# A change to a kernel

A Trainium2 kernel in raw Bass. Each change is traced through the code before it is run; then its result is given, and at the end why.

## The inputs

From the reference program:

~~~python
D_MODEL = 1024
BATCH = 1
SEQ = 128
DEPTH = 2
DEC_BATCH = 1
DEC_SEQ = 512
PAST_LEN = 256
GRID_W = 64
MIX_WIDTH = D_MODEL
ATT_WIDTH = MIX_WIDTH // 2
CONV_WIDTH = MIX_WIDTH - ATT_WIDTH
N_ATT_HEADS = 4
V_HEAD_DIM = ATT_WIDTH // N_ATT_HEADS
QK_HEAD_DIM = V_HEAD_DIM // 2
N_CONV_GROUPS = 8
CONV_K = 3
ROPE_BASE = 10000.0
D_FF = 2816
N_EXPERTS = 8
TOP_K = 2
D_FF_EXPERT = 1408
N_DENSE = (DEPTH + 1) // 2
N_MOE = DEPTH // 2
N_MOD = 6
Q_BLOCK = 128
NORM_EPS = 1e-6
IN_COLS = 3 * ATT_WIDTH + 3 * CONV_WIDTH
kernel_name = 'hybrid_diffattn_shortconv_prefix_dit_step'
_drawn_inputs = setup_inputs
def setup_inputs(seed: int = 0) -> dict:
    key = jax.random.key(seed)
    ks = jax.random.split(key, 21)
    f32 = jnp.float32
    def nrm(k, shape, s):
        return jax.random.normal(k, shape, f32) * s
    return {
        'x_prompt': nrm(ks[0], (BATCH, SEQ, D_MODEL), 1.0),
        'x_sample': nrm(ks[1], (DEC_BATCH, DEC_SEQ, D_MODEL), 1.0),
        'cache_k': nrm(ks[2], (DEC_BATCH, DEPTH, PAST_LEN, N_ATT_HEADS, 2, QK_HEAD_DIM), 1.0),
        'cache_v': nrm(ks[3], (DEC_BATCH, DEPTH, PAST_LEN, N_ATT_HEADS, V_HEAD_DIM), 1.0),
        'c': nrm(ks[4], (DEC_BATCH, D_MODEL), 1.0),
        'c_ctx': nrm(ks[5], (D_MODEL,), 1.0),
        'w_ada': nrm(ks[6], (DEPTH, D_MODEL, N_MOD * D_MODEL), 0.5 * D_MODEL ** -0.5),
        'b_ada': nrm(ks[7], (DEPTH, N_MOD * D_MODEL), 0.01),
        'norm_mix_g': 1.0 + nrm(ks[8], (DEPTH, D_MODEL), 0.02),
        'norm_ffn_g': 1.0 + nrm(ks[9], (DEPTH, D_MODEL), 0.02),
        'w_in': nrm(ks[10], (DEPTH, D_MODEL, IN_COLS), D_MODEL ** -0.5),
        'lambda_qk': nrm(ks[11], (DEPTH, 4, QK_HEAD_DIM), 0.1),
        'subln_g': 1.0 + nrm(ks[12], (DEPTH, V_HEAD_DIM), 0.02),
        'conv_w': nrm(ks[13], (DEPTH, CONV_K, CONV_WIDTH), CONV_K ** -0.5),
        'w_out': nrm(ks[14], (DEPTH, MIX_WIDTH, D_MODEL), MIX_WIDTH ** -0.5),
        'w_gu_dense': nrm(ks[15], (N_DENSE, D_MODEL, 2 * D_FF), D_MODEL ** -0.5),
        'w_down_dense': nrm(ks[16], (N_DENSE, D_FF, D_MODEL), D_FF ** -0.5),
        'w_router': nrm(ks[17], (N_MOE, D_MODEL, N_EXPERTS), D_MODEL ** -0.5),
        'w_gu_moe': nrm(ks[18], (N_MOE, N_EXPERTS, D_MODEL, 2 * D_FF_EXPERT), D_MODEL ** -0.5),
        'w_down_moe': nrm(ks[19], (N_MOE, N_EXPERTS, D_FF_EXPERT, D_MODEL), D_FF_EXPERT ** -0.5),
        'final_g': 1.0 + nrm(ks[20], (D_MODEL,), 0.02),
    }
def setup_inputs(seed=0):
    import zlib
    import numpy as np
    out = dict(_drawn_inputs(seed))
    spreads = {}
    factors = {'norm_mix_g': 2.804,
     'norm_ffn_g': 3.576,
     'subln_g': 24.885,
     'final_g': 8.812,
     'cache_k': 8.0,
     'cache_v': 8.0}
    for name, (base, spread) in spreads.items():
        noise = np.random.default_rng([zlib.crc32(name.encode()), seed]).standard_normal(out[name].shape)
        drawn = base * np.exp(spread * noise) if base else spread * noise
        out[name] = __import__('jax').numpy.asarray(drawn.astype(out[name].dtype))
    for name, factor in factors.items():
        out[name] = (out[name] * factor).astype(out[name].dtype)
    return out
~~~

## The kernel

This version passes the check below. Parts that the changes do not touch are left out, as marked.

~~~python
from contextlib import ExitStack
import concourse.bass as bass
from concourse import mybir
P = 128
D = 1024
KB = D // P
CTX, LAT, PAST = 128, 512, 256
T = CTX + LAT
HALF = T // 2
TT = T // P
NKEY = LAT + PAST
KCOLS = T + PAST
KT = KCOLS // P
LAYERS = 2
HEADS, QK, VH = 4, 64, 128
CONV_BLOCKS = 4
EXPERTS = 8
CAP = 208
ROUNDS = -(-T // CAP)
ST = -(-CAP // P)
ROWS = [min(P, CAP - P * _i) for _i in range(ST)]
FF = 1408
FB = FF // P
EPS = 1e-6
CHUNK = 8 * P
RAW, SPLIT = 6, 3
ADA_CH, IN_CH, OUT_CH, UNIT_CH = 48, 24, 8, 33
LAM_INIT = [0.8 - 0.6 * 2.718281828459045 ** (-0.3 * l) for l in range(LAYERS)]
SWAP = [(i + 16) % 32 for i in range(32)]
F32 = mybir.dt.float32
F32R = mybir.dt.float32r
U32 = mybir.dt.uint32
I32 = mybir.dt.int32
ALU = mybir.AluOpType
ACT = mybir.ActivationFunctionType
AX = mybir.AxisListType.X
SEGMENTS = [(0, slice(0, CTX), slice(0, CTX), 0), (0, slice(CTX, HALF), slice(CTX, HALF), 1),
            (1, slice(0, HALF), slice(HALF, T), 1)]
TOKENS_OF = [(slice(0, CTX), 0), (slice(CTX, T), 1)]
def unit_groups():
    groups = []
    for c in range(2 * FB):
        groups.append((c, c, True, True, [(i, i) for i in range(KB)]))
    pieces = [(d, k) for d in range(KB) for k in range(FB)]
    for c in range(FB):
        part = [(i, *pieces[8 * c + i]) for i in range(8)]
        for d in sorted({p[1] for p in part}):
            mine = [(i, k) for i, dd, k in part if dd == d]
            groups.append((2 * FB + c, 2 * FB + d, mine[0][0] == 0, mine[-1][1] == FB - 1, mine))
    return groups
UNIT = unit_groups()
EXPERT = [("gather", i, i, None) for i in range(2)] + [("turn", i, 2 + i, None) for i in range(ST)] \
    + [("scatter", t, 4 + t, None) for t in range(TT)] + [("gu", c, 12 + c, c) for c in range(2 * FB)] \
    + [("down", k, 34, 2 * FB + k) for k in range(FB)]
EXPERT_BLOCKS = 36
EXPERT_OPERANDS = 2 + FB + ST
GENERAL = ROUNDS * EXPERTS
LAST_E = EXPERTS - 1
PRELOAD = RAW + 2
FAR = 65536.0
START = [("idx", 0, 0)] + [("xt", 0, t) for t in range(TT)]
def main_items():
    out = START + [("tr", 0, 0), ("tr", 0, 1)]
    for e in range(EXPERTS):
        for c in range(2 * FB):
            out.append(("gu", e, c))
            if e < LAST_E and c == 13:
                out.append(("idx", e + 1, 0))
            if e == LAST_E and c in (5, 6):
                out.append(("turn", e, c - 5))
        if e < LAST_E:
            out += [("tr", e + 1, 0), ("tr", e + 1, 1)]
        for k in range(FB):
            out.append(("down", e, k))
            if e == LAST_E and k % 2 == 0 and k // 2 < TT:
                out.append(("comb", e, k // 2))
    return out
def main_plan():
    rows, q, g, n = [], 0, 0, 0
    for kind, e, i in main_items():
        if kind == "comb":
            rows.append((kind, e, i, None, None, None))
            continue
        c = n if kind in ("gu", "down") else None
        rows.append((kind, e, i, q, g if kind != "down" else g - (2 if i else 0), c))
        q += 1
        g += (2 if i == 0 else 0) if kind == "down" else 1
        n += c is not None
    return rows, q, g, n
MAIN, MAIN_Q, MAIN_G, MAIN_N = main_plan()
MAIN_REST = MAIN[1:]
LAST_ORDER = [(0, 0), (1, 0), (0, 1), (1, 1), (2, 0), (2, 1), (3, 0), (3, 1), (4, 0), (4, 1)]
LO_BASE = [0]
for _e in range(EXPERTS):
    LO_BASE.append(LO_BASE[-1] + 2 + FB + (2 * ST if _e == LAST_E else 0))
ADA_FIRST = [("rows", 0, 0), ("rows", 0, 1), ("rows", 1, 0), ("turn", 0, 0), ("norm", 0, 0), ("rows", 1, 1),
             ("spread", 0, 0), ("turn", 1, 0)]
ADA_BLOCK = {("rows", 0): 0, ("rows", 1): 1, ("turn", 0): 2, ("turn", 1): 3, ("norm", 0): 4, ("spread", 0): 4}
QUAD = 4
def mingle(items, groups, allowed):
    ada = [("rows", g, q) for g in groups for q in range(2)]
    spots = [i for i in range(len(items)) if allowed(i)]
    at = {}
    for n, row in enumerate(ada):
        i = n * len(spots) // len(ada)
        at.setdefault(spots[i], []).append(("ada",) + row)
        if row[2] == 1:
            at.setdefault(spots[min(i + 1, len(spots) - 1)], []).append(("ada", "turn", row[1], 0))
    out = []
    for i, item in enumerate(items):
        out.append(item)
        out += at.get(i, [])
    return out
DENSE = mingle([("unit", u, i) for u in range(2) for i in range(len(UNIT))], range(5, 9),
               lambda i: i > 1 and i % len(UNIT) < 2 * FB)
IN_KINDS = [("k", j) for j in range(4)] + [("q", j) for j in range(4)] + [("v", j) for j in range(4)] \
    + [("gc", j) for j in range(4)] + [("xin", j) for j in range(4)] + [("gb", j) for j in range(4)]
IN_SEQ = {l: [] for l in range(LAYERS)}
for _c, (_kind, _j) in enumerate(IN_KINDS):
    for _l in range(LAYERS):
        IN_SEQ[_l].append((_kind, _j))
        if _kind == "gc":
            IN_SEQ[_l].append(("turn", _j))
IN_SEQ[0] = mingle(IN_SEQ[0], range(2, 5), lambda i: i > 0)
IN_SEQ[1] = mingle(IN_SEQ[1], range(9, 12), lambda i: i > 0)
def numbered(seq):
    out, c = [], 0
    for item in seq:
        has = item[0] == "unit" and UNIT[item[2]][2] or item[0] not in ("turn", "unit", "ada")
        out.append((item, c if has else None))
        c += has
    return out, c
def blocks_of(seq):
    at, count, out = {}, 0, []
    for item in seq:
        key = item if item[0] == "ada" else (item[1], UNIT[item[2]][1])
        if key not in at:
            at[key] = count
            count += 1
        out.append(at[key])
    return out, count
IN_ITEMS = {l: numbered(IN_SEQ[l]) for l in range(LAYERS)}
DENSE_ITEMS = numbered(DENSE)
DENSE_BLOCKS = blocks_of(DENSE)
PAD = {}
def plan():
    at, n, q, g = {}, 0, 0, 0
    for l in range(LAYERS):
        items, chunks = IN_ITEMS[l]
        steps = [("ada", 0, len(ADA_FIRST), 5)] if l == 0 else []
        steps += [("norm1", 0, 2 * l, l), ("in", chunks, len(items), len(items)),
                 ("sub", 0, HEADS, None), ("out", OUT_CH, OUT_CH, OUT_CH), ("norm2", 0, 2, 1)]
        if l % 2 == 0:
            steps += [("ffn", DENSE_ITEMS[1], len(DENSE), DENSE_BLOCKS[1])]
        else:
            steps += [("route", 0, 3 + TT, 3 + TT),
                      ("ffn", MAIN_N, MAIN_Q, MAIN_G)]
        for name, dn, dq, dg in steps:
            if dg is None:
                dg = (1 - g) % 4
                PAD[l] = dg
            at[l, name] = (n, q, g)
            n, q, g = n + dn, q + dq, g + dg
    return at
AT = plan()
NORM_AT = [(0, ADA_FIRST.index(("norm", 0, 0)), ADA_BLOCK["norm", 0]), AT[0, "norm2"], AT[1, "norm1"],
           AT[1, "norm2"]]
SPREAD_AT = [ADA_FIRST.index(("spread", 0, 0))] + [_at[1] + 1 for _at in NORM_AT[1:]]
ROWS_AT = [AT[0, "ada"][1] + ADA_FIRST.index(("rows", 0, 0))] + [
    AT[_l, _stage][1] + _i for _l, _stage, _seq in ((0, "in", IN_SEQ[0]), (0, "ffn", DENSE), (1, "in", IN_SEQ[1]))
    for _i, _item in enumerate(_seq) if _item[:2] == ("ada", "rows")]
ROWS_FIRST = [AT[0, "ada"][1] + ADA_FIRST.index(("rows", _g, _q)) for _g in range(2) for _q in range(2)]
STEPS = [(h, t, 0, CTX) if t == 0 else (h, t, CTX, NKEY) for h in range(HEADS) for t in range(TT)]
NS = len(STEPS)
def tails(i):
    return sum(nk > 512 for _, _, _, nk in STEPS[:i + 1])
TAILS = tails(NS - 1)
def hybrid_step(nc, xT, condT, ada_w, in_w, out_w, gu_w, down_w, router_w, b_ada, g_mix, g_ffn, g_fin, lam_qk,
                subln, conv_w, kcT, vc, cos, sin, ident, iota, below, moe_down_w, y, newk, newv):
    with ExitStack() as ctx:
        def sb(name, shape, dt=F32, c=ctx):
            return c.enter_context(nc.sbuf_tensor(name, shape, dt))
        def sem(name):
            return ctx.enter_context(nc.semaphore(name))
        x = sb("x", [P, KB, T])
        with ExitStack() as ops:
            a_hi = sb("a_hi", [P, KB, T], F32R, c=ops)
            a_lo = sb("a_lo", [P, KB, T], F32R, c=ops)
        yab = sb("yab", [P, 2, TT, D])
        ht = yab[:, 0]
        raw = sb("raw", [P, RAW, CHUNK])
        w_hi = sb("w_hi", [P, SPLIT, CHUNK], F32R)
        w_lo = sb("w_lo", [P, SPLIT, CHUNK], F32R)
        st = sb("st", [P, 2, T])
        tt = sb("tt", [P, 2, T])
        sq = sb("sq", [P, 2, T])
        ss = sb("ss", [P, T])
        diag = sb("diag", [P, TT, P])
        rms = sb("rms", [P, HEADS, TT])
        eps = sb("eps", [P, 1])
        cos_s = sb("cos_s", [P, LAT])
        sin_s = sb("sin_s", [P, LAT])
        ones = sb("ones", [P, P])
        idn = sb("idn", [P, P])
        cond = sb("cond", [P, KB, 2])
        cs = sb("cs", [P, KB, 32])
        fold = sb("fold", [P, 2])
        bada = sb("bada", [P, LAYERS, 6 * KB])
        mods = sb("mods", [P, LAYERS, 6 * KB, 2])
        gains = sb("gains", [P, LAYERS, 2, KB, 2])
        gmix = sb("gmix", [P, LAYERS, KB])
        gffn = sb("gffn", [P, LAYERS, KB])
        tsum = sb("tsum", [P, TT])
        trms = sb("trms", [P, TT])
        cond_f = sb("cond_f", [P, ST])
        cond_row = sb("cond_row", [P, ST], U32)
        lp = sb("lp", [P, 2 * QK])
        lsum = sb("lsum", [P, LAYERS, 2])
# ... lines 219 to 287 left out
            before = sb("before", [P, TT + 1, EXPERTS], c=moe)
# ... lines 289 to 302 left out
        ps = ctx.enter_context(nc.psum_tensor("ps", [P, 4, 2, 512], F32))
        S = ps[:, 0:3].rearrange("p a b c -> p a (b c)")
        PT = ps[:, 3].rearrange("p b c -> p (b c)")[:, 0:NKEY]
        OT = ps[:, 3, 1, NKEY - 512:512].rearrange("p (a b) -> p a b", a=2)
# ... lines 307 to 320 left out
        ada_full = sem("ada_full")
        pro_full = [sem(f"pro_full{i}") for i in range(3)]
        cs_ready = sem("cs_ready")
        mod_ready = sem("mod_ready")
        x_new = sem("x_new")
        sq_done = sem("sq_done")
        ss_add = sem("ss_add")
        root_done = sem("root_done")
        diag_ready = sem("diag_ready")
        att_sum = sem("att_sum")
        att_ms = sem("att_ms")
        xn_done = sem("xn_done")
        h_done = sem("h_done")
        ahi_done = sem("ahi_done")
        alo_done = sem("alo_done")
        kq_raw = sem("kq_raw")
        kq_ready = sem("kq_ready")
        vt_ready = sem("vt_ready")
        gcx_ready = sem("gcx_ready")
        conv_ready = sem("conv_ready")
        vtok_ready = sem("vtok_ready")
        row_done = sem("row_done")
        lam_sum = sem("lam_sum")
        lam_exp = sem("lam_exp")
        scores_done = sem("scores_done")
        max_done = sem("max_done")
        exp_done = sem("exp_done")
        comb_done = sem("comb_done")
        scores_even = sem("scores_even")
        tr_done = sem("tr_done")
        tr_tail = sem("tr_tail")
        pt_tail = sem("pt_tail")
        pt_ready = sem("pt_ready")
        pv_done = sem("pv_done")
        att_ready = sem("att_ready")
        att_sq = sem("att_sq")
        att_root = sem("att_root")
        att_norm = sem("att_norm")
        silu_done = sem("silu_done")
        gate_sum = sem("gate_sum")
        up_sum = sem("up_sum")
        gate_part = sem("gate_part")
        up_part = sem("up_part")
        t_done = sem("t_done")
        dv_ready = sem("dv_ready")
        ev_ready = sem("ev_ready")
        lgT_ready = sem("lgT_ready")
        mask_ready = sem("mask_ready")
        most_ready = sem("most_ready")
        gates_set = sem("gates_set")
        gates_hi = sem("gates_hi")
        gates_ready = sem("gates_ready")
        ht_done = sem("ht_done")
        ht_out = sem("ht_out")
        tok_set = sem("tok_set")
        tok_hi = sem("tok_hi")
        tok_ready = sem("tok_ready")
        slots_ready = sem("slots_ready")
        gx_in = sem("gx_in")
        ey_ready = sem("ey_ready")
        ey_free = sem("ey_free")
        yg_out = sem("yg_out")
        zeroed = sem("zeroed")
        places_ready = sem("places_ready")
        xt_done = sem("xt_done")
        xt_sum = sem("xt_sum")
        gate_set = sem("gate_set")
        gate_out = sem("gate_out")
        rows_in = sem("rows_in")
        cond_ready = sem("cond_ready")
        gate_of_in = sem("gate_of_in")
        ey_scaled = sem("ey_scaled")
        x_added = sem("x_added")
        row_scaled = sem("row_scaled")
        tsum_done = sem("tsum_done")
        trms_ready = sem("trms_ready")
        early_in = sem("early_in")
        late_rows = sem("late_rows")
        weighed = sem("weighed")
        comb_ready = sem("comb_ready")
        hst_in = [sem(f"hst_in{i}") for i in range(2)]
        hst_hi = sem("hst_hi")
        hst_lo = sem("hst_lo")
        rcol_set = sem("rcol_set")
        rank_moved = sem("rank_moved")
        sel_ready = sem("sel_ready")
        selT_ready = sem("selT_ready")
        gslot_ready = sem("gslot_ready")
        yblk = sem("yblk")
        out_done = sem("out_done")
        k_out = sem("k_out")
        v_out = sem("v_out")
        FC0 = 2 * FB
        h_rows = nc.dram_tensor("h_rows", (T, D), F32, kind="Internal").ap()
        gates_d = nc.dram_tensor("gates_d", (2, D), F32, kind="Internal").ap()
        y_rows = nc.dram_tensor("y_rows", (LAST_E * CAP, D), F32, kind="Internal").ap()
        block = ctx.enter_context(nc.Block())
        count = 0
        operand = {}
        for l in range(LAYERS):
            for what, k in (("h1", KB), ("cat", KB), ("h2", KB), ("act", 2 * FB if l % 2 == 0 else 0)):
                if l % 2 and what == "h2":
                    k = 0
                operand[l, what] = count
                count += k
        @block.sync
        def _(sp):
            def load(n, src, it=0, per=0):
                if n >= RAW:
                    sp.wait_ge(lo_done, n - RAW + 1 + per * it)
                sp.dma_start(raw[:, n % RAW, :], src).then_inc(raw_full[n % RAW], 16)
            def load_cache(l):
                sp.dma_start(kT[:, :, T:KCOLS], kcT[l]).then_inc(cache_in[l], 16)
                sp.dma_start(vtok[:, TT:KT, :], vc[l]).then_inc(cache_in[l], 16)
            def quad(l, grp, q):
                return ada_w[l, KB * grp + QUAD * q:KB * grp + QUAD * (q + 1)].rearrange("c p d -> p c d")
            def load_rows(u, l, grp, q):
                sp.wait_ge(mm_done, ROWS_AT[u - 1] + 1)
                sp.dma_start(ada_raw[:], quad(l, grp, q)).then_inc(ada_full, 16)
            sp.dma_start(cond[:], condT).then_inc(cond_in, 16)
            sp.dma_start(ada_raw[:], quad(0, 0, 0)).then_inc(ada_full, 16)
            for dst, src in ((bada, b_ada), (idn, ident), (gmix, g_mix)):
                sp.dma_start(dst[:], src).then_inc(consts_in, 16)
            for kb in range(KB):
                sp.dma_start(x[:, kb, :], xT[:, kb, :]).then_inc(x_in[kb], 16)
                if kb == KB // 2 - 1:
                    sp.dma_start(ada_pro[:, 0], quad(0, 0, 1)).then_inc(pro_full[0], 16)
            for q in range(2):
                sp.dma_start(ada_pro[:, 1 + q], quad(0, 1, q)).then_inc(pro_full[1 + q], 16)
            n, u = 0, 1
            late = [(gffn, g_ffn), (subg, subln), (convw, conv_w), (cos_s, cos), (sin_s, sin),
                    (wr, router_w), (iot, iota), (bel, below), (lq, lam_qk.partition_broadcast(P))]
            for l in range(LAYERS):
                w = 0
                for item, c in IN_ITEMS[l][0]:
                    if c == RAW:
                        if l == 0:
                            sp.wait_ge(mm_done, ROWS_FIRST[-1] + 1)
                            for dst, src in late:
                                sp.dma_start(dst[:], src).then_inc(late_in, 16)
                        else:
                            sp.wait_ge(pv_done, l * NS)
                            sp.wait_ge(mm_done, AT[l, "norm1"][1])
                        load_cache(l)
                    if item[:2] == ("ada", "rows"):
                        load_rows(u, item[2] // 6, item[2] % 6, item[3])
                        u += 1
                    elif c is not None:
                        load(n, in_w[l, w])
                        n, w = n + 1, w + 1
                for c in range(OUT_CH):
                    load(n, out_w[l, c])
                    n += 1
                sp.wait_ge(kq_raw, 8 * l + 4)
                sp.dma_start(newk[l], kT[:, :, 0:CTX]).then_inc(k_out, 16)
                sp.wait_ge(vt_ready, 4 * (l + 1))
                sp.dma_start(newv[l], vT[:, :, 0:CTX]).then_inc(v_out, 16)
                if l % 2 == 0:
                    sp.wait_ge(alo_done, operand[l, "cat"] + KB)
                    for item, c in DENSE_ITEMS[0]:
                        if item[:2] == ("ada", "rows"):
                            load_rows(u, item[2] // 6, item[2] % 6, item[3])
                            u += 1
                        elif c is not None:
                            half, cc = item[1], UNIT[item[2]][0]
                            load(n, gu_w[2 * FB * half + cc] if cc < 2 * FB else down_w[half, cc - 2 * FB])
                            n += 1
                else:
                    def load_rows_of_gates():
                        sp.wait_ge(mm_done, AT[l, "ffn"][1] + len(START))
                        sp.wait_ge(gate_out, 32)
                        for c in range(2):
                            sp.dma_start(gate_rows[:, c, :], gates_d[c].partition_broadcast(P)).then_inc(rows_in, 16)
                        sp.dma_start(gfin_row, g_fin.partition_broadcast(P)).then_inc(rows_in, 16)
                    def store_tokens():
                        for t in range(TT):
                            for hf in range(2):
                                cols = slice(512 * hf, 512 * (hf + 1))
                                sp.wait_ge(yblk, 2 * t + hf + 1)
                                sp.dma_start(y[t * P:(t + 1) * P, cols], x_tok[:, t, cols]).then_inc(out_done, 16)
                    def source(e, cc):
                        return gu_w[2 * FB * (2 + e) + cc] if cc < 2 * FB else moe_down_w[e, cc - 2 * FB]
                    def experts(first):
                        with sp.Fori(0, EXPERTS // 2) as it:
                            for c in range(PRELOAD, 2 * UNIT_CH + PRELOAD):
                                load(n + c, source(2 * it + c // UNIT_CH, c % UNIT_CH), first + it, 2 * UNIT_CH)
                    sp.wait_ge(gate_set, 1)
                    with nc.allow_non_contiguous_dma("one value per feature, once"):
                        for c in range(2):
                            sp.dma_start(gates_d[c].rearrange("(k p) -> p k", p=P), mods[:, l, 5 * KB:6 * KB, c])\
                                .then_inc(gate_out, 16)
                    for c in range(PRELOAD):
                        if c == RAW:
                            for t in range(TT):
                                sp.wait_ge(ht_done, t + 1)
                                sp.dma_start(h_rows[t * P:(t + 1) * P, :], ht[:, t, :]).then_inc(ht_out, 16)
                        load(n + c, source(0, c))
                    sp.wait_ge(most_ready, 1)
                    with sp.If(sp.value_load(most_i[0:1, 0:1], min_val=0, max_val=T) > CAP):
                        load_rows_of_gates()
                        for t in range(TT):
                            if t >= 2:
                                sp.wait_ge(hst_lo, t - 1)
                            sp.dma_start(hst[:, t % 2, :], h_rows[t * P:(t + 1) * P, :]).then_inc(hst_in[t % 2], 16)
                        with sp.Fori(0, ROUNDS) as r:
                            experts(EXPERTS // 2 * r)
                        store_tokens()
                    with sp.Else():
                        for c in range(PRELOAD, MAIN_N):
                            if c == 2 * UNIT_CH:
                                load_rows_of_gates()
                            load(n + c, source(c // UNIT_CH, c % UNIT_CH))
                        store_tokens()
            sp.wait_ge(out_done, 16 * 2 * TT)
            sp.wait_ge(k_out, 16 * LAYERS)
            sp.wait_ge(v_out, 16 * LAYERS)
        @block.tensor
        def _(pe):
            def open_block(g, it=0, per=0):
                if g >= 4:
                    pe.wait_ge(blk_free, g - 3 + per * it)
            def product(out, wsl, opnd_hi, opnd_lo, first, last):
                s, i = wsl
                whi = w_hi[:, s, i * P:(i + 1) * P]
                wlo = w_lo[:, s, i * P:(i + 1) * P]
                for w, o, f, e in ((whi, opnd_hi, first, False), (whi, opnd_lo, False, False),
                                   (wlo, opnd_hi, False, last)):
                    for hf in range(2):
                        ins = nc.tensor.matmul(out[:, hf, 0:HALF], w, o[:, hf * HALF:(hf + 1) * HALF],
                                               start=f, stop=e)
                return ins
            def project_out(l, opnd):
                n0, q0, g0 = AT[l, "out"]
                order = [4, 5, 6, 7, 0, 1, 2, 3]
                for c in range(2, OUT_CH):
                    pe.wait_ge(lo_done, n0 + c + 1)
                    open_block(g0 + c)
                    for j, k in enumerate(order):
                        ins = product(ps[:, (g0 + c) % 4], ((n0 + c) % SPLIT, k), a_hi[:, k, :], a_lo[:, k, :],
                                      j == 0, j == KB - 1)
                    ins.then_inc(mm_done, 1)
            def sums_of(g, col, parts):
                for t in range(TT):
                    for squares in parts:
                        ins = nc.tensor.matmul(ps[:, g % 4, 0, col + t:col + t + 1], squares[:, t * P:(t + 1) * P],
                                               ones[:, 0:1], start=squares is parts[0], stop=squares is parts[-1])
                ins.then_inc(mm_done, 1)
            def spread(g, d):
                for hf in range(2):
                    ins = nc.tensor.matmul(ps[:, g % 4, hf, 0:HALF], ones[:], d[:, hf * HALF:(hf + 1) * HALF],
                                           start=True, stop=True)
                ins.then_inc(mm_done, 1)
            def norm_sums(i):
                n0, q0, g0 = NORM_AT[i]
                open_block(g0)
                pe.wait_ge(ss_add, KB * (i + 1))
                sums_of(g0, 0, [ss[:], sq[:, (KB - 1) % 2, :]])
            def norm_spread(i):
                pe.wait_ge(diag_ready, i + 1)
                spread(NORM_AT[i][2], diag[:].rearrange("p t c -> p (t c)"))
            def weigh_conditions(src, g, q, first, last):
                for hf in range(2):
                    for j in range(QUAD):
                        ins = nc.tensor.matmul(ps[32 * j:32 * (j + 1), g % 4, hf, :], cs[:, QUAD * q + j, :],
                                               src[:, j, hf * 512:(hf + 1) * 512], start=first, stop=last)
                ins.then_inc(mm_done, 1)
            def turn_rows(g, count):
                pe.wait_ge(row_done, count)
                open_block(g)
                for j in range(KB):
                    ins = nc.tensor.matmul(ps[:, g % 4, 0, 2 * j:2 * j + 2], mrow[:, j * P:(j + 1) * P], fold[:],
                                           start=True, stop=True)
                ins.then_inc(mm_done, 1)
            def two_blocks(blocks, opnd, order, j0=0, j1=KB):
                if j0 == 0:
                    for n, g in blocks:
                        pe.wait_ge(lo_done, n + 1)
                        open_block(g)
                for j in range(j0, j1):
                    k = order[j]
                    pe.wait_ge(alo_done, opnd + j + 1)
                    for n, g in blocks:
                        ins = product(ps[:, g % 4], (n % SPLIT, k), a_hi[:, k, :], a_lo[:, k, :], j == 0, j == KB - 1)
                        if j == KB - 1:
                            ins.then_inc(mm_done, 1)
            pe.wait_ge(ones_set, 1)
            for l in range(LAYERS):
                if l == 0:
                    n0, q0, g0 = AT[l, "ada"]
                    pe.wait_ge(cs_ready, 1)
                    for kind, grp, q in ADA_FIRST:
                        g = g0 + ADA_BLOCK[kind, grp]
                        if (kind, grp, q) == ("rows", 0, 0):
                            pe.wait_ge(ada_full, 16)
                            weigh_conditions(ada_raw, g, q, True, False)
                        elif kind == "rows":
                            pe.wait_ge(pro_full[2 * grp + q - 1], 16)
                            weigh_conditions(ada_pro[:, 2 * grp + q - 1], g, q, q == 0, q == 1)
                        elif kind == "norm":
                            norm_sums(0)
                        elif kind == "spread":
                            norm_spread(0)
                        else:
                            pe.wait_ge(fold_ready, 1)
                            turn_rows(g, grp + 1)
                    u = 1
                else:
                    norm_sums(2 * l)
                    norm_spread(2 * l)
                n0, q0, g0 = AT[l, "in"]
                two_blocks([(n0, g0), (n0 + 1, g0 + 1)], operand[l, "h1"], list(range(KB)))
                for b, (item, c) in enumerate(IN_ITEMS[l][0]):
                    if b < 2:
                        continue
                    kind, j = item[0], item[1]
                    if kind == "ada":
                        if item[1] == "turn":
                            turn_rows(g0 + b, item[2] + 1)
                        else:
                            open_block(g0 + b)
                            pe.wait_ge(ada_full, 16 * (u + 1))
                            weigh_conditions(ada_raw, g0 + b, item[3], True, True)
                            u += 1
                        continue
                    if kind != "turn":
                        pe.wait_ge(lo_done, n0 + c + 1)
                    open_block(g0 + b)
                    if kind == "turn":
                        pe.wait_ge(vt_ready, 4 * l + j + 1)
                        for t in range(TT):
                            ins = nc.tensor.transpose(ps[:, (g0 + b) % 4, t // 4, (t % 4) * P:(t % 4 + 1) * P],
                                                      vT[:, j, t * P:(t + 1) * P], idn[:])
                    else:
                        for k in range(KB):
                            ins = product(ps[:, (g0 + b) % 4], ((n0 + c) % SPLIT, k), a_hi[:, k, :], a_lo[:, k, :],
                                          k == 0, k == KB - 1)
                    ins.then_inc(mm_done, 1)
                if l == 0:
                    pe.wait_ge(late_in, 16 * 9)
                pe.wait_ge(blk_free, g0 + len(IN_SEQ[l]))
                pe.wait_ge(kq_ready, 8 * (l + 1))
                pe.wait_ge(cache_in[l], 32)
                pe.wait_ge(vtok_ready, 4 * (l + 1))
                def scores(*ms):
                    todo = []
                    for m in ms:
                        if m >= 2 * NS:
                            continue
                        if m >= 3:
                            pe.wait_ge(exp_done, 2 * l * NS + m - 2)
                        nk = STEPS[m // 2][3]
                        todo += [(c0, m, min(nk, c0 + 512), min(nk, c0 + 512) == nk) for c0 in range(0, nk, 512)]
                    for c0, m, c1, last in sorted(todo):
                        h, t, k0, nk = STEPS[m // 2]
                        rows = slice(QK * (m % 2), QK * (m % 2 + 1))
                        ins = nc.tensor.matmul(S[:, m % 3, c0:c1], qT[rows, h, t * P:(t + 1) * P],
                                               kT[rows, h, k0 + c0:k0 + c1], start=True, stop=True)
                        if last:
                            ins.then_inc(scores_done if m % 2 else scores_even, 1)
                def weigh_values(i):
                    h, t, k0, nk = STEPS[i]
                    pe.wait_ge(pt_ready, l * NS + i + 1)
                    for j in range(nk // P):
                        ins = nc.tensor.matmul(OT[:, i % 2, :], pT[:, i % 2, j * P:(j + 1) * P],
                                               vtok[:, k0 // P + j, h * VH:(h + 1) * VH],
                                               start=(j == 0), stop=(j == nk // P - 1))
                    ins.then_inc(pv_done, 1)
                def turn_weights(i, j0, j1, done):
                    for j in range(j0, j1):
                        ins = nc.tensor.transpose(PT[:, j * P:(j + 1) * P], pr[:, i % 2, 0, j * P:(j + 1) * P], idn[:])
                    ins.then_inc(done, 1)
                on0, oq0, og0 = AT[l, "out"]
                order = [4, 5, 6, 7, 0, 1, 2, 3]
                def first_chunks(cs_, j0, j1):
                    for j in range(j0, j1):
                        k = order[j]
                        pe.wait_ge(alo_done, operand[l, "cat"] + j + 1)
                        for c in cs_:
                            ins = product(ps[:, (og0 + c) % 4], ((on0 + c) % SPLIT, k), a_hi[:, k, :], a_lo[:, k, :],
                                          j == 0, j == KB - 1)
                            if j == KB - 1:
                                ins.then_inc(mm_done, 1)
                scores(0, 1)
                scores(2)
                for i, (h, t, k0, nk) in enumerate(STEPS):
                    scores(2 * i + 3, 2 * i + 4)
                    if i == NS - 1:
                        pe.wait_ge(exp_done, 2 * (l + 1) * NS - 2)
                        pe.wait_ge(lo_done, on0 + 1)
                        first_chunks([0], 0, HEADS)
                    pe.wait_ge(comb_done, l * NS + i + 1)
                    if i > 0:
                        pe.wait_ge(pt_ready, l * NS + i)
                    if i > 1:
                        pe.wait_ge(att_ready, l * NS + i - 1)
                    if nk > 512:
                        turn_weights(i, 4, nk // P, tr_tail)
                    turn_weights(i, 0, min(4, nk // P), tr_done)
                    if i > 0:
                        if nk > 512:
                            pe.wait_ge(pt_tail, TAILS * l + tails(i))
# ... lines 722 to 801 left out
                    def scatter(g, t, hf, u):
                        for st_ in range(ST):
                            rows = slice(0, ROWS[st_])
                            for part in (ey_hi, ey_lo):
                                ins = nc.tensor.matmul(ps[:, g % 4, hf, :], selT[rows, u, st_, t * P:(t + 1) * P],
                                                       part[rows, st_, hf * 512:(hf + 1) * 512],
                                                       start=(st_ == 0 and part is ey_hi),
                                                       stop=(st_ == ST - 1 and part is ey_lo))
                        return ins
# ... lines 811 to 833 left out
                    def turn_slots(slot, i, e):
                        slots = slice(i * P, i * P + ROWS[i])
                        for t in range(TT):
                            nc.tensor.transpose(ps[0:ROWS[i], slot, t // 4, (t % 4) * P:(t % 4 + 1) * P],
                                                sel[:, t, slots].bitcast(F32), idn[:])
                        for t in range(TT):
                            ins = nc.tensor.matmul(ps[0:ROWS[i], slot, 1, 256:258], sel[:, t, slots],
                                                   grouped[:, t, e, :], start=(t == 0), stop=(t == TT - 1))
                        return ins
                    def turn_stream(slot, t):
                        for k in range(KB):
                            ins = nc.tensor.transpose(ps[:, slot, k // 4, (k % 4) * P:(k % 4 + 1) * P],
                                                      x[:, k, t * P:(t + 1) * P], idn[:])
                        return ins
# ... lines 848 to 932 left out
                    def experts(first):
                        with pe.Fori(0, EXPERTS // 2) as it:
                            for u in range(2):
                                expert(u, it, first + it)
# ... lines 937 to 961 left out
            def split_hi(n, q, it=0, pern=0, perq=0):
                s = n % SPLIT
                act.wait_ge(raw_full[n % RAW], 16 * (n // RAW + 1) + 16 * (pern // RAW) * it)
                if q > 0:
                    act.wait_ge(mm_done, q + perq * it)
                nc.scalar.activation(w_hi[:, s, :], raw[:, n % RAW, :], ACT.Copy).then_inc(hi_done, 1)
            def square(i, kb, dst_sem=sq_done):
                m = KB * i + kb
                if i == 0:
                    act.wait_ge(x_in[kb], 16)
                else:
                    act.wait_ge(x_new, KB * (i - 1) + kb + 1)
                if m >= 2:
                    act.wait_ge(ss_add, m - 1)
                nc.scalar.activation(sq[:, m % 2, :], x[:, kb, :], ACT.Square).then_inc(dst_sem, 1)
            def root(i, width):
                n0, q0, g0 = NORM_AT[i]
                act.wait_ge(mm_done, q0 + 1)
                nc.scalar.activation(rms[:, 0, :], ps[:, g0 % 4, 0, 0:TT], ACT.Sqrt,
                                     bias=eps[:, 0:1], scale=1.0 / width).then_inc(root_done, 1)
# ... lines 982 to 998 left out
            def take_rows(grp, g0):
                nc.scalar.activation(mrow.rearrange("p (a b) -> p a b", a=2),
                                     ps[:, (g0 + ADA_BLOCK["rows", grp]) % 4, :, :], ACT.Copy).then_inc(row_done, 1)
# ... lines 1002 to 1045 left out
                def exponentials(m):
                    i, s = m // 2, m % 2
                    nk = STEPS[i][3]
                    act.wait_ge(max_done, 2 * l * NS + m + 1)
                    if i >= 2:
                        act.wait_ge(tr_done, l * NS + i - 1)
                    nc.scalar.activation(pr[:, i % 2, s, 0:nk], S[:, m % 3, 0:nk], ACT.Exp,
                                         bias=nbias[:, m % 4:m % 4 + 1],
                                         accum_out=rsum[:, STEPS[i][0], STEPS[i][1], s:s + 1])\
                        .then_inc(exp_done, 1)
                def take_tail(i):
                    nk = STEPS[i][3]
                    if i >= 2:
                        act.wait_ge(pv_done, l * NS + i - 1)
                    if nk > 512:
                        act.wait_ge(tr_tail, TAILS * l + tails(i))
                        nc.scalar.activation(pT[:, i % 2, 512:nk], PT[:, 512:nk], ACT.Copy).then_inc(pt_tail, 1)
                def take_transposed(i):
                    nk = STEPS[i][3]
                    act.wait_ge(tr_done, l * NS + i + 1)
                    nc.scalar.activation(pT[:, i % 2, 0:min(nk, 512)], PT[:, 0:min(nk, 512)], ACT.Copy)\
                        .then_inc(pt_ready, 1)
                def square_head(h):
                    act.wait_ge(att_ready, l * NS + (h + 1) * TT)
                    if h >= 2:
                        act.wait_ge(att_sum, HEADS * l + h - 1)
                    nc.scalar.activation(sq[:, h % 2, :], att[:, h, :], ACT.Square).then_inc(att_sq, 1)
# ... lines 1073 to 1141 left out
                    def slots_of(slot, u, i):
                        rows = slice(0, ROWS[i])
                        nc.scalar.activation(selT[rows, u, i, 0:512], ps[rows, slot, 0, :], ACT.Copy)
                        nc.scalar.activation(selT[rows, u, i, 512:T], ps[rows, slot, 1, 0:T - 512], ACT.Copy)
                        nc.scalar.activation(gsl[rows, u, i, :], ps[rows, slot, 1, 256:258], ACT.Copy)\
                            .then_inc(selT_ready, 1)
                    def gathered(slot, i):
                        nc.scalar.activation(
                            hg[:, 4 * i:4 * i + 4, 0, :].rearrange("p (a k) c -> p a k c", a=2),
                            ps[:, slot, :, 0:2 * CAP].rearrange("p a (k c) -> p a k c", k=2), ACT.Copy)\
                            .then_inc(ahi_done, 1)
                    def last_outputs_hi():
                        for hf in range(2):
                            for st_ in range(ST):
                                rows, cols = slice(0, ROWS[st_]), slice(512 * hf, 512 * (hf + 1))
                                act.wait_ge(ey_scaled, ST * hf + st_ + 1)
                                nc.scalar.activation(ey_hi[rows, st_, cols], ey[rows, st_, cols], ACT.Copy)\
                                    .then_inc(ahi_done, 1)
                    def token_roots():
                        for t in range(TT):
                            act.wait_ge(x_added, t + 1)
                            nc.scalar.activation(yab[:, 1, t, :], x_tok[:, t, :], ACT.Square,
                                                 accum_out=tsum[:, t:t + 1]).then_inc(tsum_done, 1)
                            act.wait_ge(tsum_done, t + 1)
                            nc.scalar.activation(trms[:, t:t + 1], tsum[:, t:t + 1], ACT.Sqrt, bias=eps[:, 0:1],
                                                 scale=1.0 / D).then_inc(trms_ready, 1)
                    def outputs_hi(g, u):
                        for st_ in range(ST):
                            rows = slice(0, ROWS[st_])
                            nc.scalar.activation(ey_hi[rows, st_, :].rearrange("p (a b) -> p a b", a=2),
                                                 ps[rows, (g + st_) % 4], ACT.Copy,
                                                 scale=gslot[rows, u, st_:st_ + 1]).then_inc(ahi_done, 1)
# ... lines 1174 to 1267 left out
                    def experts(first):
                        with act.Fori(0, EXPERTS // 2) as it:
                            for u in range(2):
                                expert(u, it, first + it)
# ... lines 1272 to 1286 left out
        def _(pool):
# ... lines 1288 to 1290 left out
            def fetch_rows(e):
                pool.wait_ge(slots_ready, e + 1)
                for st_ in range(ST):
                    nc.gpsimd.indirect_dma_start(
                        gx[0:ROWS[st_], st_, :], None, h_rows,
                        bass.IndirectOffsetOnAxis(ap=slot_row[0:ROWS[st_], st_:st_ + 1], axis=0),
                        bounds_check=T - 1, oob_is_err=False).then_inc(gx_in, 16)
            def put_rows(e):
                pool.wait_ge(ey_ready, ST * (e + 1))
                for st_ in range(ST):
                    r0 = e * CAP + st_ * P
                    nc.gpsimd.dma_start(y_rows[r0:r0 + ROWS[st_], :], ey[0:ROWS[st_], st_, :]).then_inc(yg_out, 16)
            def fetch_outputs(places, experts, done):
                for t in range(TT):
                    for o in range(2):
                        if 2 * t + o == 5:
                            pool.wait_ge(done, 16 * (2 * t + o))
                        nc.gpsimd.indirect_dma_start(
                            yab[:, o, t, :], None, y_rows[0:experts * CAP, :],
                            bass.IndirectOffsetOnAxis(ap=places[:, o, t:t + 1], axis=0),
                            bounds_check=experts * CAP - 1, oob_is_err=False).then_inc(done, 16)
            def move_rows():
                pool.wait_ge(ht_out, 16 * TT)
                fetch_rows(0)
                fetch_rows(1)
# ... lines 1316 to 1359 left out
            def link(ins):
                chain[0] += 1
                ins.then_inc(dve_step, 1)
                dve.wait_ge(dve_step, chain[0])
            def split_lo(n, it=0, pern=0):
                s = n % SPLIT
                dve.wait_ge(hi_done, n + 1 + pern * it)
                nc.vector.tensor_tensor(w_lo[:, s, :], raw[:, n % RAW, :], w_hi[:, s, :].bitcast(F32), ALU.subtract)\
                    .then_inc(lo_done, 1)
            def lo_part(dst, full, hi, done):
                dve.wait_ge(ahi_done, done)
                nc.vector.tensor_tensor(dst, full, hi.bitcast(F32), ALU.subtract).then_inc(alo_done, 1)
            def reciprocal_root(i):
                dve.wait_ge(root_done, i + 1)
                link(nc.vector.reciprocal(rms[:, 0, :], rms[:, 0, :]))
                diagonal(diag[:], 0).then_inc(diag_ready, 1)
            def diagonal(dst, h):
                return nc.vector.tensor_tensor(dst, idn[:].unsqueeze(1).broadcast_to([P, TT, P]),
                                               rms[:, h, :].unsqueeze(2).broadcast_to([P, TT, P]), ALU.mult)
            def halves(a):
                return a.rearrange("p (a b) -> p a b", a=2)
# ... lines 1381 to 1397 left out
            def residual(l, g, gate, d, x_sem=None):
                for n, (hf, cols, toks, c) in enumerate(SEGMENTS):
                    ins = nc.vector.scalar_tensor_tensor(x[:, d, toks], ps[:, g % 4, hf, cols],
                                                         mods[:, l, gate * KB + d, c:c + 1], x[:, d, toks],
                                                         op0=ALU.mult, op1=ALU.add)
                ins.then_inc(blk_free, 1)
                if x_sem is not None:
                    dve.wait_ge(blk_free, g + 1)
                    dve.sem_inc(x_sem, 1)
# ... lines 1407 to 1435 left out
            def lambda_sums(l):
                link(nc.vector.tensor_tensor(lp[:, 0:QK], lq[:, l, 0:QK], lq[:, l, QK:2 * QK], ALU.mult))
                link(nc.vector.tensor_tensor(lp[:, QK:], lq[:, l, 2 * QK:3 * QK], lq[:, l, 3 * QK:], ALU.mult))
                nc.vector.tensor_reduce(lsum[:, l, :], lp[:].rearrange("p (a b) -> p a b", a=2), AX, ALU.add)\
                    .then_inc(lam_sum, 1)
                link(nc.vector.tensor_scalar(subgs[:, l:l + 1], subg[:, l:l + 1], 1.0 - LAM_INIT[l], None,
                                             ALU.mult))
            def token_numbers():
                link(nc.vector.tensor_tensor(lp[:], iot[:, 0:P], idn[:], ALU.mult))
                link(nc.vector.tensor_reduce(pcol[:], lp[:], AX, ALU.add))
                nc.vector.tensor_scalar(tokf[:], iot[:, 0:TT], float(P), pcol[:, 0:1], ALU.mult, ALU.add)\
                    .then_inc(tok_set, 1)
# ... lines 1448 to 1528 left out
                def row_max(m):
                    if m >= 2 * NS:
                        return
                    dve.wait_ge(scores_done if m % 2 else scores_even, l * NS + m // 2 + 1)
                    nc.vector.tensor_reduce(nbias[:, m % 4:m % 4 + 1], S[:, m % 3, 0:STEPS[m // 2][3]], AX, ALU.max,
                                            negate=True).then_inc(max_done, 1)
                def take_output(i):
                    h, t, _, _ = STEPS[i]
                    dve.wait_ge(pv_done, l * NS + i + 1)
                    nc.vector.tensor_copy(att[:, h, t * P:(t + 1) * P], OT[:, i % 2, :]).then_inc(att_ready, 1)
                def sum_head(h):
                    dve.wait_ge(att_sq, HEADS * l + h + 1)
                    nc.vector.tensor_reduce(ssq[:, h, :], sq[:, h % 2, :].rearrange("p (t c) -> p t c", c=VH), AX, ALU.add)\
                        .then_inc(att_sum, 1)
# ... lines 1543 to 1572 left out
                def scale_head(h):
                    each = att[:, h, :].rearrange("p (t c) -> p t c", c=VH)
                    nc.vector.tensor_tensor(each, each, rms[:, h, :].unsqueeze(2).broadcast_to([P, TT, VH]), ALU.mult)\
                        .then_inc(att_norm, 1)
# ... lines 1577 to 1629 left out
                    def token_rows(b):
                        dve.wait_ge(ht_done, (0 if b == 1 else b - 2) + 1)
                        dve.sem_inc(blk_free, 1)
# ... lines 1633 to 1669 left out
                    def selection(e, count):
                        nc.vector.tensor_copy(rcol[:], rank[:, :, e]).then_inc(rcol_set, 1)
                        dve.wait_ge(rcol_set, count + 1)
                        for t in range(TT):
                            ins = nc.vector.tensor_scalar(sel[:, t, :], iot[:], rcol[:, t:t + 1], None, ALU.is_equal)
                        ins.then_inc(sel_ready, 1)
                    def gathered_lo(slot, i, done):
                        dve.wait_ge(ahi_done, done)
                        four = slice(4 * i, 4 * i + 4)
                        nc.vector.tensor_tensor(
                            hg[:, four, 1, :].rearrange("p (a k) c -> p a k c", a=2),
                            ps[:, slot, :, 0:2 * CAP].rearrange("p a (k c) -> p a k c", k=2),
                            hg[:, four, 0, :].bitcast(F32).rearrange("p (a k) c -> p a k c", a=2),
                            ALU.subtract).then_inc(alo_done, 1)
                        dve.wait_ge(alo_done, done)
                        dve.sem_inc(blk_free, 1)
                    def slot_gates(u):
                        nc.vector.tensor_tensor(gslot[:, u, :], gsl[:, u, :, 0], gsl[:, u, :, 1], ALU.add)\
                            .then_inc(gslot_ready, 1)
# ... lines 1689 to 1721 left out
                    def add_tokens(t, g, q):
                        dve.wait_ge(mm_done, q)
                        dve.wait_ge(xt_sum, t + 1)
                        nc.vector.tensor_tensor(x_tok[:, t, :].rearrange("p (a b) -> p a b", a=2),
                                                x_tok[:, t, :].rearrange("p (a b) -> p a b", a=2), ps[:, g % 4],
                                                ALU.add).then_inc(x_added, 1)
                        dve.wait_ge(x_added, t + 1)
                        dve.sem_inc(blk_free, 1)
                    def gated_tokens(t, g, q, count):
                        dve.wait_ge(mm_done, q)
                        row = gate_rows[:, min(t, 1), :].rearrange("p (a b) -> p a b", a=2)
                        nc.vector.tensor_tensor(tmp_row.rearrange("p (a b) -> p a b", a=2), ps[:, g % 4], row,
                                                ALU.mult).then_inc(row_scaled, 1)
                        dve.wait_ge(row_scaled, count + 1)
                        dve.sem_inc(blk_free, 1)
                        nc.vector.tensor_tensor(x_tok[:, t, :], x_tok[:, t, :], tmp_row, ALU.add).then_inc(row_scaled, 1)
                        dve.wait_ge(row_scaled, count + 2)
                    def final_tokens(t):
                        dve.wait_ge(trms_ready, t + 1)
                        link(nc.vector.reciprocal(trms[:, t:t + 1], trms[:, t:t + 1]))
                        for hf in range(2):
                            cols = slice(512 * hf, 512 * (hf + 1))
                            nc.vector.scalar_tensor_tensor(x_tok[:, t, cols], x_tok[:, t, cols], trms[:, t:t + 1],
                                                           gfin_row[:, cols], op0=ALU.mult, op1=ALU.mult)\
                                .then_inc(yblk, 1)
# ... lines 1747 to 1905 left out
                    def experts(first):
                        with dve.Fori(0, EXPERTS // 2) as it:
                            for u in range(2):
                                expert(u, it, first + it)
# ... lines 1910 to 1941 left out
def kernel(**inputs):
# ... lines 1943 to 1945 left out
    def arr(a):
        return np.ascontiguousarray(a)
    def cols(w):
        *lead, k, n = w.shape
        w = w.reshape(*lead, k // P, P, n // P, P)
        r = len(lead)
        return arr(w.transpose(*range(r), r + 2, r + 1, r, r + 3)).reshape(*lead, n // P, P, k)
    I = {k: np.asarray(v) for k, v in inputs.items()}
# ... lines 1954 to 1959 left out
    order = [4 + j for j in range(4)] + [j for j in range(4)] + [8 + j for j in range(4)] \
# ... lines 1961 to 1972 left out
    def feat(a):
        a = a.reshape(*a.shape[:-1], -1, P)
        return arr(np.moveaxis(a, -1, 0))
# ... lines 1976 to 1997 left out
    args = [nc.dram_tensor(n, a.shape, mybir.dt.from_np(a.dtype), kind="ExternalInput").ap()
            for n, a in arrays.items()]
    outs = [("y", (T, D)), ("newk", (LAYERS, P, HEADS, CTX)), ("newv", (LAYERS, P, HEADS, CTX))]
    args += [nc.dram_tensor(n, s, F32, kind="ExternalOutput").ap() for n, s in outs]
# ... lines 2002 to 2008 left out
~~~

## The check

Each version is built for the chip and then run in the instruction-level simulator with its race detector on. The run must end, and the outputs must be finite and agree with the reference within bounds. A version can fail by a data race, a semaphore race, a deadlock, NaN or inf, wrong values, a read of memory that it has not written, or a refusal by the build. The simulator fills memory that was never written with NaN and refuses most reads of bytes that still belong to an earlier tile.

## Change 1, to the kernel above

~~~diff
--- before.py
+++ after.py
@@ -15,7 +15,7 @@
 HEADS, QK, VH = 4, 64, 128
 CONV_BLOCKS = 4
 EXPERTS = 8
-CAP = 208
+CAP = 144
 ROUNDS = -(-T // CAP)
 ST = -(-CAP // P)
 ROWS = [min(P, CAP - P * _i) for _i in range(ST)]
~~~

### Trace

1. The diff has one hunk: `CAP = 208` becomes `CAP = 144`. It alters `ROUNDS`, `ROWS`, `GENERAL`, the rows of `y_rows`, the widths of `sel` and `hg`, the slices `0:2 * CAP`, `bounds_check`, and the threshold of `sp.If(... > CAP)`. `ST`, `MAIN`, `EXPERT` and `AT` depend on `ST` only.

2. Derived numbers. `ROUNDS` goes from ceil(640/208)=4 to ceil(640/144)=5. `ST` stays 2, so all block and semaphore plans keep their values. `ROWS` goes from [128, 80] to [128, 16]. `y_rows` goes from 1456 to 1008 rows. The buffers that the printed lines size by `CAP` shrink, so no space sum is needed.

3. Are the new shapes legal? In `turn_slots`, i=1, `slots` is 128:144 and the output is `ps[0:16, slot, ...]`, starting at partition 0. The fifth transpose fills bank 1 columns 0:128, and the gate sums use 256:258 of that bank, so columns stay disjoint. In `gathered`, `0:2 * CAP` is 288 fp32, inside a 512-column bank. In `scatter`, contraction over 16 rows starts at partition 0. Legal. Rows 16:128 of the second slot tile are never read by the printed users, all of which use `ROWS`.

4. Which branch runs? There are T=640 tokens, `TOP_K = 2` and 8 experts, hence 1280 assignments and a mean of 160. At least one expert has 160 or more. With most_i as the largest load, most_i > 144 holds for every input. At 208 the branch depended on the data; at 144 the If side is certain. The Else side, with `fetch_rows`, `put_rows` and the items of the main plan after `START`, is never run.

5. Loop arithmetic on the If side. `experts(EXPERTS // 2 * r)` passes 0, 4, 8, 12, 16 as `first`; each trip adds 2 * 33 = 66 chunks. 66 is divisible by `RAW` 6 and `SPLIT` 3, so the slots repeat. `load` waits `lo_done >= n-RAW+1+66*(first+it)`: on r=0, it=0, on r=2, it=2 (offset 66*10), and on r=4, it=3 (66*19), it matches the growing count. `split_hi` adds 16*11 per trip for `raw_full`, which also matches.

6. Does the source index run over? At it=3, c=66..73, `2 * it + c // UNIT_CH` is 8, so `gu_w[220..227]` is asked for. The host lines that build `gu_w` are left out; whether chunks are appended there cannot be settled. The index does not depend on `CAP`.

7. Gate rows: writes to `gates_d` increment `gate_out` by 16 twice, and `load_rows_of_gates` waits for 32 before reading them. This is closed by `sp.wait_ge(gate_out, 32)`.

8. Token rows: the writer is `sp.dma_start(h_rows[t * P:(t + 1) * P, :], ht[:, t, :]).then_inc(ht_out, 16)`, five times at c=6. The readers on the If side are `sp.dma_start(hst[:, t % 2, :], h_rows[t * P:(t + 1) * P, :])`. Which line orders them? Between them sp issues two loads, waits `most_ready`, waits `mm_done` to the `START` count, and waits `gate_out`. For t of 2 or more it waits `hst_lo`. None names `ht_out`. The gate stores precede the h_rows stores, so `gate_out` says nothing of them.

9. Could the queue order it? The Trainium skill's DMA page says that two DMAs on the same engine and queue are not ordered for a later read of an earlier write, and that only the completion semaphore orders them. The printed wait on `ht_out` is `pool.wait_ge(ht_out, 16 * TT)` in `move_rows`, followed by `fetch_rows`; no printed line passes that on to sp.

10. Could another chain pass it on? `mm_done` at the `START` count depends on the idx and xt blocks: `turn_slots` reads `sel`, and `turn_stream` reads `x`; neither reads h_rows. Evacuation of xt into `x_tok` may carry a wait in lines left out, as may the producer of `most_ready`. Those are unseen; `token_rows` shows only a wait on `ht_done`, which precedes the store. On the printed lines the pair t=0 write and t=0 read is unordered.

11. Remaining places. `store_tokens` waits `yblk` 2t+hf+1, matching the two increments in `final_tokens`. The hst slot reuse waits `hst_lo` t-1: at t=2 for 1, at t=4 for 3, consistent with one increment per tile. `expert` and `weights_of_experts` are partly left out, so their values in five rounds cannot be verified; the rounds cover 5*144=720 slots, enough for 640 tokens.

12. Weighing. Geometry and counts hold up, so wrong values or a refusal is less likely. The certain consequence is that the If side now runs, and its read of `h_rows` has no visible completion wait. The forecast is a DRAM data race there; the main doubt is an unseen transitive wait.

Verdict before the run: it fails with a data race (chance of passing: 42 in 100).

### Result

The version failed with a data race.

~~~text
RaceCondition: Single-core race (core 0)
READ(h_rows) without proper synchronization with prior op WRITE(h_rows) that updates ht_out to 16, but this READ only waited on ht_out >= 0. Both are SDMA packets (numbered per (queue, engine) ring, over the whole run, in the order their producers registered them): prior is packets on HWDGE queue of SP (qSPDynamicHW) engines 0,1,2,3,4,5,6,7,8,9,10,11,12,13,14,15 (#191 on engine 0); current is packets on HWDGE queue of SP (qSPDynamicHW) engines 0,1,2,3,4,5,6,7,8,9,10,11,12,13,14,15 (#201 on engine 0): same ring (engine 0), but no packet from #191 up to (not including) #201 carries DMB, and a bi [cut]
Prior Instruction I-403 :  SP DMACopy wait:S[ht_done]>=1 out=[dt.float32@h_rows_set:[[1024, 128], [1, 1024]]] in=[dt.float32@yab_set:[[10240, 128], [1, 1024]]] queue=qSPDynamicHW mode=Copy oob_is_err=True cce_op=AluOpType.bypass single_packet=False ant_dge_precooked=True  update:S[ht_out]+=16
Current Instruction I-433 :  SP DMACopy out=[dt.float32@x_set+3072:[[5120, 128], [1, 1024]]] in=[dt.float32@h_rows_set:[[1024, 128], [1, 1024]]] queue=qSPDynamicHW mode=Copy oob_is_err=True cce_op=AluOpType.bypass single_packet=False ant_dge_precooked=True  update:S[hst_in0]+=16
~~~

## Trying a fix

Steps 8 to 10 found this. I-403 stores the t=0 `h_rows` tile and raises `ht_out` to 16; I-433 reads it into `hst` having waited only `ht_out >= 0`. The message is cut. Sync needs the full 16 * TT before its first read.

~~~diff
--- before.py
+++ after.py
@@ -519,4 +519,5 @@
                     with sp.If(sp.value_load(most_i[0:1, 0:1], min_val=0, max_val=T) > CAP):
                         load_rows_of_gates()
+                        sp.wait_ge(ht_out, 16 * TT)
                         for t in range(TT):
                             if t >= 2:
~~~

Five stores raise `ht_out` by 16 each, so the wait for 80 proves every tile landed before any read. The stores precede the branch and need nothing from it, so no deadlock should follow, and no count or space changes. The main risk is a second fault in the If side: its five rounds, the chunks asked for at `2 * it + c // UNIT_CH` equal to 8, or a left-out wait. A pass is somewhat more likely than not. Chance of passing: 66 in 100.

The patched version passed the check.

The run confirms that with the wait on `ht_out` the If side ends with correct outputs in the simulator, five rounds included; the patched version was not run on a chip. The patch cures the fault. It gives up the overlap of the first `hst` read with the later `h_rows` stores. One semaphore per tile, waited for before the read of that tile, would also order them; the full `16 * TT` is needed only because the five stores share `ht_out`. The forecast's worry about `gu_w` rested on left-out lines.

## Why change 1 failed

The Trainium skill's DMA page gives the deciding rule: two DMAs through one engine and queue are not ordered for a read after a write; the completion semaphore orders them. Before the change the same unguarded read passed, most likely because the Else side ran and the read lay in a branch not taken.

On a chip. A chip could therefore read stale rows. The waits in between make that less likely, but none guarantees it (not run).

The trace in hindsight. Step 8 decided it, with step 4 making the branch certain and step 9 supplying the rule.

Step 1 is false where it makes `MAIN` and `AT` depend on `ST`: the code that builds them names neither `ST` nor `CAP`. `ST` itself is computed from `CAP`. The plans keep their values all the same.

Step 3 is false in "never read by the printed users, all of which use `ROWS`". `slot_gates` reads `gsl[:, u, :, 0]` with no slice of partitions, so it also takes the partitions of the second slot column past `ROWS`. Who writes those is not printed.

Step 10 ties `turn_slots` to the `START` blocks without support. `START` holds only idx and xt items, the plans list turn items apart from idx, and the code of the idx block is not printed. Step 11 calls `expert` and `weights_of_experts` partly left out, but the body of `expert` is not printed at all and the name `weights_of_experts` does not appear in the printed code.

Steps 6, 10 and 11 leaned on left-out lines, and so did step 4 where it puts `fetch_rows` and `put_rows` on the Else side. The message settles step 10: no unseen chain orders the pair. The patched version's pass settles the doubts about `gu_w` and five rounds for the simulator.

To carry over. When a constant that feeds a runtime branch condition changes, work out which side now runs and check that side's own semaphore waits: a wait on another engine's path in the other branch, or a shared DMA queue, does not order a DMA that reads back what an earlier DMA wrote.
